# A change to a kernel

A Trainium2 kernel in Tile. Each change is traced through the code before it is run; then its result is given, and at the end why.

## The inputs

From the reference program:

~~~python
D_MODEL = 1024
BATCH = 1
SEQ = 512
DEPTH = 2
HEAD_DIM = 64
N_Q_HEADS = 8
N_KV_HEADS = 2
GQA_GROUP = N_Q_HEADS // N_KV_HEADS
WINDOW = 128
ROPE_THETA = 10000.0
RET_HEADS = 4
RET_QK_DIM = 128
RET_V_DIM = 2 * RET_QK_DIM
RET_CHUNK = 128
RET_THETA = 10000.0
D_FF = 4 * D_MODEL
EPS = 1e-6
ATT_Q = N_Q_HEADS * HEAD_DIM
ATT_KV = N_KV_HEADS * HEAD_DIM
RET_QK = RET_HEADS * RET_QK_DIM
RET_V = RET_HEADS * RET_V_DIM
SPLIT_SIZES = (ATT_Q, ATT_KV, ATT_KV, RET_QK, RET_QK, RET_V, RET_V, D_MODEL, D_MODEL)
W_IN = sum(SPLIT_SIZES)
SPLIT_POINTS = tuple(int(v) for v in np.cumsum(SPLIT_SIZES)[:-1])
GRID_W = 64
CTX_LEN = 256
D_MIX = D_MODEL
D_MLSTM = D_MIX // 2
D_NA = D_MIX - D_MLSTM
H_MLSTM = D_MLSTM // HEAD_DIM
H_NA = D_NA // HEAD_DIM
N_GATE = 4 * H_MLSTM
D_IN = 4 * D_MLSTM + 3 * D_NA + N_GATE
MLSTM_CHUNK = 64
NA_ROWS_MAX = 8
NA_COLS = 16
D_FF_2 = 4 * D_MODEL
N_MOD = 6
ROPE_BASE = 10000.0
F_BIAS_LO = 3.0
F_BIAS_HI = 6.0
_drawn_inputs = setup_inputs
def setup_inputs(seed=0):
    out = dict(first_inputs(seed))
    for name, value in second_inputs(seed + 1).items():
        if name != "x":
            out[name + "_2"] = value
    return out
def setup_inputs(seed=0):
    import zlib
    import numpy as np
    out = dict(_drawn_inputs(seed))
    spreads = {}
    factors = {'sinks': 6.938,
     'norm1_g_2': 5.777,
     'mlstm_norm_g_2': 8.0,
     'rpb_2': 8.0,
     'norm2_g_2': 4.381,
     'final_g_2': 2.844}
    for name, (base, spread) in spreads.items():
        noise = np.random.default_rng([zlib.crc32(name.encode()), seed]).standard_normal(out[name].shape)
        drawn = base * np.exp(spread * noise) if base else spread * noise
        out[name] = jnp.asarray(drawn.astype(out[name].dtype))
    for name, factor in factors.items():
        out[name] = (out[name] * factor).astype(out[name].dtype)
    return out
~~~

## The kernel

This version passes the check below. Parts that the changes do not touch are left out, as marked.

~~~python
import itertools
import numpy as np
import concourse.bass as bass
from concourse import mybir
F32 = mybir.dt.float32
F32R = mybir.dt.float32r
AF = mybir.ActivationFunctionType
ALU = mybir.AluOpType
AX = mybir.AxisListType
PSUM = bass.MemoryType.PSUM
NEG = -1.0e30
EPS = 1e-6
T = 512
D = 1024
KT = 8
# ... lines 16 to 26 left out
    rope = np.stack([np.cos(ang), np.sin(ang) * sgn[:, None]], 1)
# ... lines 28 to 55 left out
    for pr in range(4):
# ... lines 57 to 75 left out
def woven(main, nmain, side, nside):
    j = 0
    for i, _ in enumerate(main):
        while side is not None and j * nmain < (i + 1) * nside:
            j += 1
            if next(side, StopIteration) is StopIteration:
                side = None
        yield
    if side is not None:
        yield from side
def weave(main, nmain, side, nside):
    run(woven(main, nmain, side, nside))
def run(*gens):
    for g in gens:
        for _ in g:
            pass
def mesh(*parts):
    order = sorted(((i + 0.5) / n, k) for k, (_, n) in enumerate(parts) for i in range(n))
    for _, k in order:
        next(parts[k][0], None)
def staged(n, *stages):
    for i in range(n + len(stages) - 1):
        for d in reversed(range(len(stages))):
            if 0 <= i - d < n:
                stages[d](i - d)
        yield
def chain(*gens):
    for g in gens:
        yield from g
class Net:
# ... lines 106 to 108 left out
        self.A = A
# ... lines 110 to 112 left out
    def mark(self, label):
        if self.marks is not None:
            self.marks.append((self.nc.next_id(), label))
# ... lines 116 to 122 left out
    def t(self, pool, shape, dt=F32, tag=None, bufs=None):
        tag = tag or self.nm("t")
        kw = {} if bufs is None else {"bufs": bufs}
        return pool.tile(shape, dt, name=self.nm(tag), tag=tag, **kw)
    def u(self, n=T, dt=F32):
        return self.t(self.up, [128, T], dt, "u")[:, :n]
    def ps(self, tag):
        return self.t(self.pp[tag], [128, 512], F32, tag)
# ... lines 131 to 143 left out
    def split(self, src, n=T, into=None):
        nc = self.nc
        hi, lo = into or self.pair(n)
        nc.scalar.activation(hi, src, AF.Copy)
        nc.vector.tensor_tensor(lo, src, hi.bitcast(F32), op=ALU.subtract)
        return hi, lo
    def scaled_split(self, src, g):
        nc = self.nc
        hi, lo = self.pair(T)
        nc.scalar.activation(hi, src, AF.Copy, scale=g)
        nc.vector.scalar_tensor_tensor(lo, src, g, hi.bitcast(F32), op0=ALU.mult, op1=ALU.subtract)
        return hi, lo
    def w_load(self, ap, kt, cols):
        st = self.t(self.wp, [128, 2048], F32, "wst", 2)
# ... lines 158 to 162 left out
        hi = self.t(self.wp, [128, 1024], F32R, "whi", 3)
        lo = self.t(self.wp, [128, 1024], F32R, "wlo", 3)
# ... lines 165 to 170 left out
        C = ap.shape[1]
        per = 2048 // (kt * 128)
        for c0 in range(0, C, per * 128):
# ... lines 174 to 178 left out
        mm = self.nc.tensor.matmul
        mm(out=ps, lhsT=wh, rhs=xh, start=first, stop=False)
        mm(out=ps, lhsT=wh, rhs=xl, start=False, stop=False)
        mm(out=ps, lhsT=wl, rhs=xh, start=False, stop=last)
    def gemm_t(self, w, xs, n, kt, order=None):
        wh, wl = w
        ps = self.ps("g")[:, :n]
        order = list(order or range(kt))
# ... lines 187 to 189 left out
    def products(self, ap, xs, n, kt, sink, order=None):
        for i, w in enumerate(self.w_tiles(ap, kt)):
            sink(i, self.gemm_t(w, xs, n, kt, order))
            yield
    def tok_products(self, ap, xs, nb, evac):
        cols = ap.shape[1]
        kper = 1024 // cols
        ws = []
        for k0 in range(0, KT, kper):
            v = self.w_load(ap[k0 * 128 : (k0 + kper) * 128, :], kper, cols)
            ws.append(self.w_split(v, kper, cols))
        mm = self.nc.tensor.matmul
# ... lines 202 to 212 left out
    def sq_acc(self, acc, src, first, n=T):
# ... lines 214 to 231 left out
    def tok_sums(self, ps, accs, nb):
        mm = self.nc.tensor.matmul
        for b in range(nb):
            for i, a in enumerate(accs):
                mm(out=ps[:, b : b + 1], lhsT=a[:, b * 128 : (b + 1) * 128], rhs=self.ones[:, 0:1],
                   start=i == 0, stop=i == len(accs) - 1)
# ... lines 238 to 244 left out
        nb = n // 128
        ps = self.ps("t")
# ... lines 247 to 249 left out
        src = col
# ... lines 251 to 255 left out
        row = self.u(n)
# ... lines 257 to 273 left out
        src = self.packed(n)
        xs = []
# ... lines 276 to 290 left out
    def rotate(self, ps, cos, sin, kind, scale=1.0):
        nc = self.nc
        z, zs = self.u(), self.u()
        nc.scalar.activation(z, ps, AF.Copy, scale=scale)
        self.swap_dma(zs, z, kind)
        nc.vector.tensor_tensor(z, z, cos, op=ALU.mult)
        nc.gpsimd.tensor_tensor(zs, zs, sin, op=ALU.mult)
        nc.vector.tensor_tensor(z, z, zs, op=ALU.add)
        return z
# ... lines 300 to 302 left out
        src = z[p0 : p0 + 64]
        nc.scalar.activation(h2[0:64], src, AF.Copy)
        nc.scalar.activation(h2[64:128], src, AF.Copy)
        same = h2[p0 : p0 + 64].bitcast(F32)
# ... lines 307 to 309 left out
    def query_stack(self, z, p0, n, perm=None):
        nc = self.nc
        qs = self.u(n, F32R)
        o = 64 - p0
        src = z[p0 : p0 + 64]
        a, b = qs[p0 : p0 + 64], qs[o : o + 64]
        if perm is not None:
            src, a, b = perm(src, False), perm(a, True), perm(b, True)
        nc.scalar.activation(a, src, AF.Copy)
        nc.vector.tensor_tensor(b, src, a.bitcast(F32), op=ALU.subtract)
        return qs
    def consts(self):
        nc, A = self.nc, self.A
        cp = self.cp
        self.ident = self.t(cp, [128, 128])
        nc.sync.dma_start(out=self.ident, in_=A["c_id"])
        self.ones = self.t(cp, [128, 1])
        nc.gpsimd.memset(self.ones, 1.0)
    def attention(self, zq, zk, av, sink8, ao):
# ... lines 329 to 335 stand in the diff
            qs[p] = [self.query_stack(zq[p], 64 * j, T) for j in range(2)]
        def scores(i):
# ... lines 338 to 345 stand in the diff
            nb = 1 if b == 0 else 2
# ... lines 347 to 366 stand in the diff
            pt = self.ps("t")
            for c in range(nb):
                for j in range(2):
                    nc.tensor.transpose(pt[:, (2 * c + j) * 128 : (2 * c + j + 1) * 128],
                                        ss[:, j, c * 128 : (c + 1) * 128], self.ident)
            P = self.u()
            if i % 2 == 0:
                nc.scalar.activation(P[:, : 256 * nb], pt[:, : 256 * nb], AF.Copy)
            else:
                V.tensor_copy(P[:, : 256 * nb], pt[:, : 256 * nb])
# ... lines 377 to 401 stand in the diff
        for jb in range(4):
            n = T - 128 * jb
            ps = self.ps("s")
            js = slice(128 * jb, 128 * jb + 128)
# ... lines 406 to 410 left out
        rs, sq = [], []
        for e in range(2):
# ... lines 413 to 416 left out
            r, s = self.u(), self.u()
            nc.scalar.activation(r, ps, AF.Copy)
# ... lines 419 to 427 stand in the diff
        for e in range(2):
            nc.gpsimd.tensor_tensor(rs[e], rs[e], gt[e], op=ALU.mult)
# ... lines 430 to 439 left out
        nc.vector.tensor_tensor(z, ps, row, op=ALU.mult)
# ... lines 441 to 446 left out
        nc.vector.tensor_tensor(z, ps, row, op=ALU.mult)
        nc.scalar.activation(z, z, AF.Sigmoid)
        return z
    def mlp(self, w1, w2, xs, n, done, parts=4):
# ... lines 451 to 462 left out
        nc, A = self.nc, self.A
# ... lines 464 to 493 left out
        _, row = self.rms_end(acc)
# ... lines 495 to 502 left out
    def hybrid(self, l, acc, hs, gm, sink8):
        nc, A = self.nc, self.A
        w_in = A["w_in"][l]
        self.mark(f"z{l}")
        col, row = self.rms_end(acc)
# ... lines 508 to 514 left out
        av = self.t(self.bp, [128, 4, 128], F32, "av", 1)
# ... lines 516 to 518 left out
        def projections():
            for h in range(4):
                for o in (768, 1280):
                    yield from self.products(
                        w_in[:, o + 128 * h : o + 128 * h + 128], hs, T, KT,
                        lambda i, ps: qk.append(self.split(self.rotate(ps, rot[:, 2], rot[:, 3], 1))))
                v = self.t(self.bp, [128, 4, 256], F32, "rv", 4)
                vs.append(v)
                yield from self.tok_products(
                    w_in[:, 1792 + 256 * h : 2048 + 256 * h], hs, 4,
# ... lines 529 to 535 stand in the diff
            return self.products(w_in[:, 2816 + 256 * h : 3072 + 256 * h], hs, T, KT,
                                 lambda i, ps: gates.append(self.silu_gate(ps, row)))
# ... lines 538 to 548 left out
        mx = []
# ... lines 550 to 568 left out
        xs = self.get_x(self.xd)
        acc = self.u()
        hs = []
# ... lines 572 to 576 left out
        _, r2 = self.rms_end(acc, square=True)
# ... lines 578 to 606 left out
        nc, A = self.nc, self.A
        self.vc = self.t(self.cp, [128, 2, 128])
        rows = self.u()
# ... lines 610 to 613 left out
        for i, nm in enumerate(("norm1_g_2", "norm2_g_2")):
# ... lines 615 to 618 left out
        ps = self.ps("t")
# ... lines 620 to 628 left out
        self.mods = [self.t(self.cp, [128, 48, 2]) for _ in range(2)]
    def modulation(self, l):
        nc, A = self.nc, self.A
# ... lines 632 to 660 left out
    def modulate(self, xs, acc, mod, which, c, n, hs):
        nc = self.nc
        _, row = self.rms_end(acc, n=n)
        sh = lambda k: mod[:, 24 * which + k, c : c + 1]
        sc = lambda k: mod[:, 24 * which + 8 + k, c : c + 1]
        if n != T:
            h = self.t(self.hp, [128, KT, 2, n], F32R, "hc", 1)
        yield
        for k in range(KT):
            t = self.u(n)
            nc.scalar.activation(t, xs[k], AF.Copy, scale=sc(k))
            (nc.gpsimd if k % 2 else nc.vector).tensor_tensor(t, t, row, op=ALU.mult)
            hi, lo = self.pair(n) if n == T else (h[:, k, 0], h[:, k, 1])
            nc.scalar.activation(hi, t, AF.Identity, bias=sh(k))
            nc.vector.scalar_tensor_tensor(lo, t, sh(k), hi.bitcast(F32), op0=ALU.add, op1=ALU.subtract)
            hs.append((hi, lo))
            yield
    def gate_weights(self, w_in, l):
        nc, A = self.nc, self.A
        raw = self.u(256).rearrange("p (k c) -> p k c", k=KT)
        nc.sync.dma_start(out=raw, in_=w_in[:, 3584:3616].rearrange("(k p) c -> p k c", p=128))
        st = self.t(self.wp, [128, 2048], F32, "wst", 2)[:, :1024].rearrange("p (k c) -> p k c", k=KT)
# ... lines 683 to 685 left out
        bias = self.t(self.bp, [128, 1], F32, "gb", 2)
# ... lines 687 to 693 left out
        nch = n // 128
        V = nc.vector
        row = lambda: self.u(n)[0:64]
# ... lines 697 to 703 left out
        nc.scalar.activation(e, e, AF.Exp, scale=-1.0)
        s = row()
        V.tensor_scalar(s, e, 2.0, None, op0=ALU.add)
        V.reciprocal(s, s)
        V.tensor_tensor(s, s, e, op=ALU.mult)
        V.tensor_tensor(e, s, s, op=ALU.mult)
# ... lines 710 to 714 left out
        V.scalar_tensor_tensor(p, p, 1.0, s, op0=ALU.add, op1=ALU.mult)
        V.tensor_scalar(fz, fz, 0.0, None, op0=ALU.min)
# ... lines 717 to 726 left out
        V.tensor_tensor_scan(m[fw], fz[fw], ig[fw], i_fw, op0=ALU.add, op1=ALU.max)
        V.tensor_tensor_scan(m[bw, ::-1], fz[bw, ::-1], ig[bw, ::-1], i_bw, op0=ALU.add, op1=ALU.max)
        V.tensor_tensor_scan(b[fw], rst[fw], fz[fw], 0.0, op0=ALU.mult, op1=ALU.add)
# ... lines 730 to 732 left out
        V.tensor_tensor(a, b, m, op=ALU.subtract)
# ... lines 734 to 750 left out
        V.tensor_tensor(g(tmp), g(a), mb(0), op=ALU.add)
# ... lines 752 to 763 left out
        dr = self.t(self.dp, [2, 64, T])
# ... lines 765 to 768 left out
    def gate_cols(self, rows, n):
        nc = self.nc
        V = nc.vector
        nch = n // 128
        dr, mend, e1, e2, we = rows
        cols = self.t(self.bp, [128, 4, 4, 2, 8], F32, "gcols", 2)
# ... lines 775 to 787 left out
        wc = self.t(self.bp, [128, 8, 4], F32, "wc", 2)
        V.tensor_copy(wc[:, :, 0:nch], psw[:, 0 : 8 * nch].rearrange("p (i c) -> p i c", c=nch))
        return dr, cols, wc, mend
    def states(self, s, n, C, st):
        nc = self.nc
        V = nc.vector
        km, va = s["km"], s["va"]
        _, cols, wc, _ = s["gates"]
# ... lines 796 to 802 stand in the diff
                nc.tensor.transpose(ps[:, 128 * c : 128 * c + 128], km[p][:, 128 * c : 128 * c + 128], self.ident)
            kt[p] = self.u(n)
            nc.scalar.activation(kt[p], ps[:, :n], AF.Copy)
            hs = slice(2 * p, 2 * p + 2)
            vw[p] = [self.t(self.bp, [128, 4, 2, 65], F32, "vw", 3) for _ in range(2)]
            for d in range(2):
# ... lines 809 to 835 stand in the diff
        V = nc.vector
# ... lines 837 to 862 stand in the diff
                for h in range(2):
                    r = 32 * e + 2 * p + h
                    nc.sync.dma_start(out=wb[64 * h : 64 * h + 64], in_=dr[1, r : r + 1, :n].broadcast_to([64, n]))
                V.tensor_tensor(wb, wb, qm[p], op=ALU.mult)
# ... lines 867 to 914 stand in the diff
        nch = n // 128
        nh = 2 * nch
        hv = H.rearrange("p (h e) -> p h e", e=64)
        wide = lambda ap: ap.unsqueeze(2).broadcast_to([128, nh, 64])
        mu, var, rs = [self.t(self.bp, [128, 8], F32, tag, 2)[:, :nh] for tag in ("mu", "var", "hrs")]
        V.tensor_reduce(mu, hv, axis=AX.X, op=ALU.add)
        V.tensor_scalar(mu, mu, -1.0 / 64, None, op0=ALU.mult)
        V.tensor_tensor(hv, hv, wide(mu), op=ALU.add)
        sq = self.u(n)
        nc.scalar.activation(sq, H, AF.Square)
        V.tensor_reduce(var, sq.rearrange("p (h e) -> p h e", e=64), axis=AX.X, op=ALU.add)
        for c in range(nch):
            cs = slice(128 * c, 128 * c + 128)
            nc.gpsimd.tensor_tensor(H[:, cs], H[:, cs], so[c][:, 128 * p : 128 * p + 128], op=ALU.mult)
        self.rstd_cols(rs, var, 64)
        V.tensor_tensor(hv, hv, wide(rs), op=ALU.mult)
    def out_gate(self, w, hs, n, l, so):
        nc = self.nc
        mg = self.u()
        nc.sync.dma_start(out=mg, in_=self.A["mlstm_norm_g_2"][l].unsqueeze(0).broadcast_to([128, T]))
        so += [self.u() for _ in range(n // 128)]
        for c0 in range(0, T, 256):
            cs = slice(c0, c0 + 256)
            def sink(b, ps):
                nc.scalar.activation(so[b][:, cs], ps, AF.Sigmoid)
                nc.gpsimd.tensor_tensor(so[b][:, cs], so[b][:, cs], mg[:, cs], op=ALU.mult)
            yield from self.tok_products(w[:, 1536 + c0 : 1792 + c0], hs, n // 128, sink)
    def proj(self, w, hs, n, res, scale=1.0):
        src = self.packed(n)
        def sink(i, ps):
            res.append(next(src))
            self.nc.scalar.activation(res[-1], ps, AF.Copy, scale=scale)
        return self.products(w, hs, n, KT, sink)
# ... lines 948 to 985 stand in the diff
            h, b = divmod(i, 2)
            if i == 0:
# ... lines 988 to 1005 stand in the diff
            for c in range(2):
                nc.tensor.transpose(pt[:, 128 * c : 128 * c + 128], P[:, 128 * c : 128 * c + 128], self.ident)
            PT = units[i] = self.u(256)
# ... lines 1009 to 1028 stand in the diff
        rp = self.A["rpb_pad"]
        for qr in range(8):
            off = rp[l, h, qr, 0:1].offset
            src = bass.AP(rp.tensor, off, [[1, 16], [47, 8], [1, 32]])
# ... lines 1033 to 1036 left out
        for c0, w in ((16, 16), (8, 8), (8, 8), (0, 16), (16, 16), (0, 16), (8, 8), (16, 8)):
# ... lines 1038 to 1041 left out
    def na_x(self, l, zq, zk, V, zkc, vc, ys):
        nc = self.nc
        mm = nc.tensor.matmul
        grid = lambda ap: ap.rearrange("p (r c) -> p r c", c=64)
        def perm(ap, out):
            if out:
                return ap.rearrange("p (b r c) -> p r b c", b=4, r=8)
            return ap.rearrange("p (r b c) -> p r b c", r=8, b=4)
        def patch(ap, v0, v1):
            ap = grid(ap)
            if v1 < 3:
                return [(256, ap[:, :, 16 * v0 + 8 : 16 * v0 + 40].rearrange("p r (j c) -> p j r c", j=2))]
# ... lines 1054 to 1060 stand in the diff
                        self.query_stack(zq[p], p0, T, perm), self.bias_table(l, h))
        def scores(i):
            h, b = divmod(i, 4)
            o, v0, v1 = blocks[b]
            if i == 0:
# ... lines 1066 to 1079 stand in the diff
                mm(out=S[:, c : c + n], lhsT=lq, rhs=hi, start=True, stop=False)
                mm(out=S[:, c : c + n], lhsT=lq, rhs=lo, start=False, stop=True)
                c += n
            nc.vector.tensor_tensor_reduce(S[:, 256:512], S[:, 256:512], tb[:, o : o + 256], 1.0, mx[:, 0:1],
# ... lines 1084 to 1090 stand in the diff
            for c in range(4):
                nc.tensor.transpose(pt[:, 128 * c : 128 * c + 128], P[:, 128 * c : 128 * c + 128], self.ident)
            PT = units[i] = self.u()
            nc.scalar.activation(PT[:, 0:224], pt[:, 0:224], AF.Copy)
# ... lines 1095 to 1116 stand in the diff
        def sink(i, ps):
            z = self.u()
# ... lines 1119 to 1135 left out
        for c0 in range(0, T, 256):
            yield from self.tok_products(w[:, c0 : c0 + 256], hs, 2,
                                         lambda b, ps: nc.scalar.activation(v[b][:, c0 : c0 + 256], ps, AF.Copy))
    def ctx_na_proj(self, l, hs, s, need_out=True):
# ... lines 1140 to 1145 left out
    def gates(self, l, hs, n, m0):
        gw, bias = self.gate_weights(self.A["w_in_2"][l], l)
        rows = []
        steps = self.gate_rows(self.gemm_t(gw, hs, n, KT), bias, n, m0, rows)
        next(steps)
        return rows, steps
    def ctx_ml_proj(self, l, hs, s, need_out=True):
        w = self.A["w_in_2"][l]
        rows, steps = self.gates(l, hs, 256, None)
        yield
        s["km"], s["qm"] = [], []
        yield from woven(chain(self.proj(w[:, 512:1024], hs, 256, s["km"]), self.v_aug(w[:, 1024:1536], hs, 256, s)),
                         3, steps, 3)
        s["gates"] = self.gate_cols(rows, 256)
        if need_out:
            yield from self.proj(w[:, 0:512], hs, 256, s["qm"], 0.125)
    def x_proj(self, l, hs, s, m0, so):
        nc = self.nc
# ... lines 1164 to 1189 stand in the diff
        def add(m, ps):
            V.scalar_tensor_tensor(xs[m], ps, mod[:, 16 + m, c : c + 1], xs[m], op0=ALU.mult, op1=ALU.add)
            self.sq_acc(acc, xs[m], m == 0, n)
        return acc, self.products(self.A["w_out_2"][l], ys, n, KT, add, [4, 5, 6, 7, 0, 1, 2, 3])
    def mlp2(self, l, xs, hs, mod, c, n, acc, parts):
        V = self.nc.vector
# ... lines 1196 to 1200 left out
    def ctx_start(self):
        nc = self.nc
        self.cacc = self.u(256)
        src = self.packed(256)
        xc = []
        for k, ps in self.transposes(self.load_tokens(self.A["ctx_2"][0], 256), 256):
# ... lines 1207 to 1211 left out
        self.hc = []
        yield from self.modulate(xc, self.cacc, self.mods[0], 0, 1, 256, self.hc)
    def second_block(self, xs, acc):
        C = 256
# ... lines 1216 to 1221 stand in the diff
            ymc, ync, soc = [], [], []
            w = self.A["w_in_2"]
            self.mark("ctxna0")
# ... lines 1225 to 1261 stand in the diff
            xacc = self.u()
            mesh((self.mlp2(0, xs, hx, mods[0], 0, T, xacc, 4), 65), (self.modulate(xc, cacc, mods[1], 0, 1, C, hc), 10))
            self.mark("ctx1")
            sc, stc, sx = {}, {}, {}
# ... lines 1266 to 1287 stand in the diff
            run(g)
            self.mark("xmlp1")
            xacc = self.u()
            run(self.mlp2(1, xs, hx, mods[1], 0, T, xacc, 4))
            self.mark("end")
            _, row = self.rms_end(xacc)
# ... lines 1294 to 1297 left out
    def mix_in(self, l, ys):
        xs = self.get_x(self.xd)
        acc, g = self.mix_out(l, xs, ys, self.mods[l], 0, T)
        run(g)
        hx = []
# ... lines 1303 to 1308 left out
        P = self.pool
# ... lines 1310 to 1333 left out
~~~

## The check

Each version is built for the chip and then run in the instruction-level simulator with its race detector on. The run must end, and the outputs must be finite and agree with the reference within bounds. A version can fail by a data race, a semaphore race, a deadlock, NaN or inf, wrong values, a read of memory that it has not written, or a refusal by the build. The simulator fills memory that was never written with NaN and refuses most reads of bytes that still belong to an earlier tile. Tile gives a tile its slot at its first write; tiles of one tag take their slots in the order in which the code first writes them, while other ready work may be reordered; a deadlock over slots is found when the kernel is built.

## Change 1, to the kernel above

~~~diff
--- before.py
+++ after.py
@@ -329,7 +329,7 @@
         nc = self.nc
         V = nc.vector
         mm = nc.tensor.matmul
-        keys, qs, pairs, units = {}, {}, {}, {}
+        keys, qs, outs, units = {}, {}, {}, {}
         def prep(p):
             if p % 2 == 0:
                 keys[p // 2] = self.key_pairs(zk, 64 * (p // 2), T)
@@ -338,8 +338,6 @@
             p, b = divmod(i, 4)
             if i == 0:
                 prep(0)
-            if b == 0:
-                pairs[p] = [self.t(self.bp, [128, 4, 2], F32, tag, 3) for tag in ("mx", "den")]
             if b == 2 and p < 3:
                 prep(p + 1)
             kh, kl = keys[p // 2]
@@ -347,20 +345,26 @@
             nk = 128 * nb
             k0 = (b + 1 - nb) * 128
             S = self.ps("s").rearrange("p (j k) -> p j k", j=2)
-            mx, den = pairs[p][:2]
+            mx, den, nm = [self.t(self.bp, [128, 2], F32, tag, 4) for tag in ("mx", "den", "nm")]
             ss = self.u().rearrange("p (j k) -> p j k", j=2)
-            nm = self.t(self.bp, [128, 2], F32, "nm", 3)
             for j in range(2):
                 lq = qs[p][j][:, b * 128 : (b + 1) * 128]
                 mm(out=S[:, j, :nk], lhsT=lq, rhs=kh[:, k0 : k0 + nk], start=True, stop=False)
                 mm(out=S[:, j, :nk], lhsT=lq, rhs=kl[:, k0 : k0 + nk], start=False, stop=True)
+            s8 = sink8[:, 2 * p : 2 * p + 2]
             for j in range(2):
                 V.tensor_tensor_reduce(ss[:, j, :nk], S[:, j, :nk], self.band[:, 256 - nk :], 1.0,
-                                       sink8[:, 2 * p + j : 2 * p + j + 1], ALU.add, ALU.max, mx[:, b, j : j + 1])
-            V.tensor_scalar(nm, mx[:, b], -0.125, None, op0=ALU.mult)
+                                       s8[:, j : j + 1], ALU.add, ALU.max, mx[:, j : j + 1])
+            V.tensor_scalar(nm, mx, -0.125, None, op0=ALU.mult)
+            V.tensor_tensor(mx, s8, mx, op=ALU.subtract)
             for j in range(2):
                 nc.scalar.activation(ss[:, j, :nk], ss[:, j, :nk], AF.Exp, bias=nm[:, j : j + 1], scale=0.125,
-                                     accum_out=den[:, b, j : j + 1])
+                                     accum_out=den[:, j : j + 1])
+            nc.scalar.activation(mx, mx, AF.Exp, scale=0.125)
+            V.tensor_tensor(den, den, mx, op=ALU.add)
+            V.reciprocal(den, den)
+            nc.scalar.activation(ss[:, 0, :nk], ss[:, 0, :nk], AF.Copy, scale=den[:, 0:1])
+            V.tensor_scalar(ss[:, 1, :nk], ss[:, 1, :nk], den[:, 1:2], None, op0=ALU.mult)
             units[i] = (nb, k0, ss)
         def turn(i):
             nb, k0, ss = units[i]
@@ -377,25 +381,17 @@
             units[i] = (nb, k0, P)
         def values(i):
             p, b = divmod(i, 4)
-            nb, k0, P = units[i]
+            nb, k0, P = units.pop(i)
             if b == 0:
-                pairs[p].append(self.na_pair())
-            po = pairs[p][2]
+                outs[p] = self.ps("o")
             g = 64 * (p // 2)
-            for j in range(2):
-                for c in range(nb):
-                    mm(out=po[:, b, j], lhsT=P[:, (2 * c + j) * 128 : (2 * c + j + 1) * 128],
-                       rhs=av[:, k0 // 128 + c, g : g + 64], start=c == 0, stop=c == nb - 1)
+            for c in range(nb):
+                for j in range(2):
+                    mm(out=outs[p][64 * j : 64 * j + 64, 128 * b : 128 * b + 128], lhsT=av[:, k0 // 128 + c, g : g + 64],
+                       rhs=P[:, (2 * c + j) * 128 : (2 * c + j + 1) * 128], start=c == 0, stop=c == nb - 1)
             if b == 3:
-                mx, den, _ = pairs[p]
-                V.tensor_tensor(mx, sink8[:, 2 * p : 2 * p + 2].unsqueeze(1).broadcast_to([128, 4, 2]), mx, op=ALU.subtract)
-                nc.scalar.activation(mx, mx, AF.Exp, scale=0.125)
-                V.tensor_tensor(den, den, mx, op=ALU.add)
-                pairs[p] = self.na_norm(po, den, 4)
-        def finish(i):
-            if i % 4 == 3:
-                self.na_finish(pairs[i // 4], 4, None, ao)
-        return staged(16, scores, turn, values, finish)
+                ao.append(self.split(outs[p]))
+        return staged(16, scores, lambda i: None, turn, lambda i: None, values)
     def retention(self, h, q, k, v, gate, rt):
         nc = self.nc
         sm = []
@@ -419,9 +415,11 @@
             nc.scalar.activation(s, ps, AF.Square)
             rs.append(r)
             sq.append(s)
+            if e:
+                nc.vector.tensor_tensor(s, s, sq[0], op=ALU.add)
             yield
         ps = self.ps("o")
-        self.tok_sums(ps, sq, 4)
+        self.tok_sums(ps, sq[1:], 4)
         col = self.t(self.sp, [128, 4], F32, "rc", 2)
         self.rstd_cols(col, ps[:, 0:4], 256)
         gt = gate()
@@ -529,7 +527,7 @@
                     lambda b, ps: nc.scalar.activation(v[:, b], ps, AF.Copy, scale=col[:, b : b + 1]))
         ao = []
         self.mark(f"att{l}")
-        weave(projections(), 24, self.attention(z[:4], z[4], av, sink8, ao), 19)
+        weave(projections(), 24, self.attention(z[:4], z[4], av, sink8, ao), 20)
         self.mark(f"ret{l}")
         rt, gates, sg = [], [], []
         def ret_gates(h):
@@ -796,7 +794,8 @@
         nch = n // 128
         if st is not None:
             new = st["C"] = self.t(self.bp, [128, 4, 2, 65], F32, "C", 1)
-        kt, vw, St = {}, {}, {}
+        kt, vw = {}, {}
+        rows = [(slice(64 * h, 64 * h + 64), slice(65 * h, 65 * h + 65)) for h in range(2)]
         def turn(p):
             ps = self.ps("t")
             for c in range(nch):
@@ -809,27 +808,28 @@
                 nc.gpsimd.tensor_tensor(vw[p][d][:, 0:nch], va[:, :, hs],
                                         cols[:, 0:nch, 2, d, hs].unsqueeze(3).broadcast_to([128, nch, 2, 65]), op=ALU.mult)
         def chain_(p):
-            S = St[p] = self.t(self.bp, [128, 2, 4, 65], F32, "St", 2)
+            S = self.sb[p % 2]
             for d in range(2):
-                s0 = 0 if d == 0 else nch - 1
-                if C is None:
-                    nc.gpsimd.memset(S[:, d, s0], 0.0)
-                else:
-                    nc.gpsimd.tensor_copy(S[:, d, s0], C[:, p, d])
+                order = list(range(nch)) if d == 0 else list(range(nch - 1, -1, -1))
+                for r, e in rows:
+                    if C is None:
+                        nc.gpsimd.memset(S[r, d, order[0], e], 0.0)
+                    else:
+                        nc.gpsimd.tensor_copy(S[r, d, order[0], e], C[r, p, d])
                 ps = self.ps("t")
                 for c in range(nch):
                     for h in range(2):
                         nc.tensor.matmul(out=ps[64 * h : 64 * h + 64, 65 * c : 65 * c + 65],
                                          lhsT=kt[p][:, 128 * c + 64 * h : 128 * c + 64 * h + 64], rhs=vw[p][d][:, c, h],
                                          start=True, stop=True)
-                order = list(range(nch)) if d == 0 else list(range(nch - 1, -1, -1))
                 for i, c in enumerate(order if st is not None else order[:-1]):
-                    dst = S[:, d, order[i + 1]] if i < nch - 1 else new[:, p, d]
-                    V.scalar_tensor_tensor(dst, S[:, d, c], wc[:, 2 * p + d, c : c + 1], ps[:, 65 * c : 65 * c + 65],
-                                           op0=ALU.mult, op1=ALU.add)
-        return turn, chain_, St
+                    for r, e in rows:
+                        dst = S[r, d, order[i + 1], e] if i < nch - 1 else new[r, p, d]
+                        V.scalar_tensor_tensor(dst, S[r, d, c, e], wc[r, 2 * p + d, c : c + 1], ps[r, 65 * c : 65 * c + 65],
+                                               op0=ALU.mult, op1=ALU.add)
+        return turn, chain_
     def mlstm_states(self, s, n, st):
-        turn, chain_, _ = self.states(s, n, None, st)
+        turn, chain_ = self.states(s, n, None, st)
         return staged(4, turn, chain_)
     def mlstm(self, s, n, C, st, so, ys):
         nc = self.nc
@@ -837,26 +837,30 @@
         km, qm, vaug = s["km"], s["qm"], s["va"]
         dr, cols, _, _ = s["gates"]
         nch = n // 128
-        g = lambda ap: ap.rearrange("p (c t) -> p c t", t=128)
-        turn_k, chain_, St = self.states(s, n, C, st)
+        per = nch
+        turn_k, chain_ = self.states(s, n, C, st)
         qw, Ws, Ss, Hs = {}, {}, {}, {}
         idle = lambda i: None
+        def at(i):
+            return i // per, i % per // 2 * 2, i % 2
         def weights(i):
-            p, j, d = i // 4, i // 2 % 2, i % 2
-            h = 2 * p + j
-            r = 32 * d + h
-            W = Ws[i] = self.u(n)
-            nc.sync.dma_start(out=W, in_=dr[0, r : r + 1, :n].broadcast_to([128, n]))
-            nc.gpsimd.tensor_tensor(g(W), g(W), self.tri[:, d].unsqueeze(1).broadcast_to([128, nch, 128]), op=ALU.add)
-            for c in range(nch):
-                cs = slice(128 * c, 128 * c + 128)
-                nc.scalar.activation(W[:, cs], W[:, cs], AF.Exp, bias=cols[:, c, 0, d, h : h + 1])
-            if i % 4 == 0:
+            p, c0, d = at(i)
+            r = 32 * d + 2 * p
+            W = Ws[i] = self.u().rearrange("p (j c t) -> p j c t", j=2, c=2)
+            for j in range(2):
+                nc.sync.dma_start(out=W[:, j].rearrange("p c t -> p (c t)"),
+                                  in_=dr[0, r + j : r + j + 1, 128 * c0 : 128 * c0 + 256].broadcast_to([128, 256]))
+            wf = W.rearrange("p j c t -> p (j c) t")
+            nc.gpsimd.tensor_tensor(wf, wf, self.tri[:, d].unsqueeze(1).broadcast_to([128, 4, 128]), op=ALU.add)
+            for j in range(2):
+                for c in range(2):
+                    nc.scalar.activation(W[:, j, c], W[:, j, c], AF.Exp, bias=cols[:, c0 + c, 0, d, 2 * p + j : 2 * p + j + 1])
+            if i % per == 0:
                 turn_k(p)
         def prepare(i):
-            if i % 4:
+            p, c0, d = at(i)
+            if i % per:
                 return
-            p = i // 4
             qw[p] = []
             for e in range(2):
                 wb = self.u(n)
@@ -867,48 +871,52 @@
                 qw[p].append(wb)
             chain_(p)
         def scores(i):
-            p, j, d = i // 4, i // 2 % 2, i % 2
-            p0 = 64 * j
+            p, c0, d = at(i)
             if d == 0:
-                S = Ss[i] = self.ps("s")
-                for c in range(nch):
-                    cs = slice(128 * c, 128 * c + 128)
-                    nc.tensor.matmul(out=S[:, cs], lhsT=km[p][p0 : p0 + 64, cs], rhs=qm[p][p0 : p0 + 64, cs], start=True, stop=True)
-            V.tensor_tensor(Ws[i], Ws[i], Ss[i - d][:, :n], op=ALU.mult)
+                S = Ss[i] = [self.ps("s") for _ in range(2)]
+                for c in range(2):
+                    for j in range(2):
+                        cs = slice(128 * (c0 + c), 128 * (c0 + c) + 128)
+                        nc.tensor.matmul(out=S[j][:, 128 * c : 128 * c + 128],
+                                         lhsT=km[p][64 * j : 64 * j + 64, cs], rhs=qm[p][64 * j : 64 * j + 64, cs],
+                                         start=True, stop=True)
+            W = Ws[i].rearrange("p j c t -> p j (c t)")
+            for j in range(2):
+                V.tensor_tensor(W[:, j], W[:, j], Ss[i - d][j][:, 0:256], op=ALU.mult)
         def outs(i):
-            p, j, d = i // 4, i // 2 % 2, i % 2
-            h, p0 = 2 * p + j, 64 * j
+            p, c0, d = at(i)
             W = Ws.pop(i)
-            o = self.ps("t")[:, : 65 * nch].rearrange("p (c e) -> p c e", e=65)
-            for c in range(nch):
-                cs = slice(128 * c, 128 * c + 128)
-                nc.tensor.matmul(out=o[:, c], lhsT=W[:, cs], rhs=vaug[:, c, h], start=True, stop=False)
-                nc.tensor.matmul(out=o[:, c], lhsT=qw[p][d][p0 : p0 + 64, cs], rhs=St[p][p0 : p0 + 64, d, c], start=False, stop=True)
-            den = self.t(self.bp, [128, 4], F32, "mden", 3)[:, :nch]
-            V.scalar_tensor_tensor(den, o[:, :, 64], -1.0, cols[:, 0:nch, 3, d, h], op0=ALU.mult, op1=ALU.max)
-            V.tensor_tensor(den, den, o[:, :, 64], op=ALU.max)
+            o = self.ps("t")[:, 0:260].rearrange("p (c j e) -> p c j e", c=2, j=2)
+            for c in range(2):
+                nc.tensor.matmul(out=o[:, c].rearrange("p j e -> p (j e)"), lhsT=qw[p][d][:, 128 * (c0 + c) : 128 * (c0 + c) + 128],
+                                 rhs=self.sb[p % 2][:, d, c0 + c], start=True, stop=False)
+                for j in range(2):
+                    nc.tensor.matmul(out=o[:, c, j], lhsT=W[:, j, c], rhs=vaug[:, c0 + c, 2 * p + j], start=False, stop=j == 1)
+            den = self.t(self.bp, [128, 2, 2], F32, "mden", 3)
+            V.scalar_tensor_tensor(den, o[:, :, :, 64], -1.0, cols[:, c0 : c0 + 2, 3, d, 2 * p : 2 * p + 2], op0=ALU.mult, op1=ALU.max)
+            V.tensor_tensor(den, den, o[:, :, :, 64], op=ALU.max)
             V.reciprocal(den, den)
-            rb = den.unsqueeze(2).broadcast_to([128, nch, 64])
-            if i % 4 == 0:
+            rb = den.unsqueeze(3).broadcast_to([128, 2, 2, 64])
+            if i % per == 0:
                 Hs[p] = self.u(n)
-            H = Hs[p].rearrange("p (c j e) -> p c j e", j=2, e=64)
-            dst = H[:, :, j]
+            dst = Hs[p][:, 128 * c0 : 128 * c0 + 256].rearrange("p (c j e) -> p c j e", j=2, e=64)
             if d == 0:
-                V.tensor_tensor(dst, o[:, :, 0:64], rb, op=ALU.mult)
+                V.tensor_tensor(dst, o[:, :, :, 0:64], rb, op=ALU.mult)
             else:
-                tv = self.u(n)[:, : 64 * nch].rearrange("p (c e) -> p c e", e=64)
-                V.tensor_tensor(tv, o[:, :, 0:64], rb, op=ALU.mult)
+                tv = self.u(256).rearrange("p (c j e) -> p c j e", j=2, e=64)
+                V.tensor_tensor(tv, o[:, :, :, 0:64], rb, op=ALU.mult)
                 nc.gpsimd.tensor_tensor(dst, dst, tv, op=ALU.add)
-            if i % 4 == 3:
+            if i % per == per - 1:
                 self.head_norm(Hs[p], p, so, n)
         def turn(i):
-            if i % 4 != 3:
+            if i % per != per - 1:
                 return
+            p = i // per
             ps = self.ps("t")
             for c in range(nch):
-                nc.tensor.transpose(ps[:, 128 * c : 128 * c + 128], Hs[i // 4][:, 128 * c : 128 * c + 128], self.ident)
+                nc.tensor.transpose(ps[:, 128 * c : 128 * c + 128], Hs[p][:, 128 * c : 128 * c + 128], self.ident)
             ys.append(self.split(ps[:, :n], n))
-        return staged(16, weights, prepare, scores, idle, outs, idle, idle, turn)
+        return staged(4 * per, weights, prepare, scores, idle, outs, idle, idle, turn)
     def head_norm(self, H, p, so, n):
         nc = self.nc
         V = nc.vector
@@ -948,38 +956,32 @@
     def v_aug(self, w, hs, n, st):
         nc = self.nc
         nch = n // 128
-        va = st["va"] = self.t(self.bp, [128, nch, 8, 65], F32, f"va{nch}", 1)
+        va = st["va"] = self.t(self.bp, [128, 4, 8, 65], F32, "va", 1)[:, :nch]
         nc.gpsimd.memset(va[:, :, :, 64:65], 1.0)
         for c0 in range(0, T, 256):
             yield from self.tok_products(
                 w[:, c0 : c0 + 256], hs, nch,
                 lambda b, ps: nc.scalar.activation(va[:, b, c0 // 64 : c0 // 64 + 4, 0:64],
                                                    ps.rearrange("p (h e) -> p h e", e=64), AF.Copy))
-    def na_pair(self, tag="o"):
-        return self.ps(tag).rearrange("p (b j e) -> p b j e", j=2, e=64)
-    def na_norm(self, po, den, nb):
-        V = self.nc.vector
-        V.reciprocal(den[:, 0:nb], den[:, 0:nb])
-        ot = self.u(128 * nb)
-        V.tensor_tensor(ot.rearrange("p (b e) -> p b e", e=64), po[:, 0:nb].rearrange("p b j e -> p (b j) e"),
-                        den[:, 0:nb].rearrange("p b j -> p (b j)").unsqueeze(2).broadcast_to([128, 2 * nb, 64]), op=ALU.mult)
-        return ot
-    def na_finish(self, ot, nb, perm, ys):
-        nc = self.nc
-        n = 128 * nb
-        pt = self.ps("t")
-        for b in range(nb):
-            nc.tensor.transpose(pt[:, 128 * b : 128 * b + 128], ot[:, 128 * b : 128 * b + 128], self.ident)
+    def na_finish(self, po, n, perm, ys):
+        nc = self.nc
         hi, lo = self.pair(n)
-        src = pt[:, :n]
-        a, b_, s = (hi, lo, src) if perm is None else (perm(hi, False), perm(lo, False), perm(src, True))
+        src = po[:, :n]
+        a, b, s = (hi, lo, src) if perm is None else (perm(hi, False), perm(lo, False), perm(src, True))
         nc.scalar.activation(a, s, AF.Copy)
-        nc.vector.tensor_tensor(b_, s, a.bitcast(F32), op=ALU.subtract)
+        nc.vector.tensor_tensor(b, s, a.bitcast(F32), op=ALU.subtract)
         ys.append((hi, lo))
+    def na_scale(self, P, den, on_act):
+        nc = self.nc
+        nc.vector.reciprocal(den, den)
+        if on_act:
+            nc.scalar.activation(P, P, AF.Copy, scale=den)
+        else:
+            nc.vector.tensor_scalar(P, P, den, None, op0=ALU.mult)
     def na_ctx(self, zq, zk, vc, ys):
         nc = self.nc
         mm = nc.tensor.matmul
-        heads, pairs, units = {}, {}, {}
+        heads, outs, units = {}, {}, {}
         def prep(h):
             heads[h] = (self.key_pairs(zk[h // 2], 64 * (h % 2), 256), self.query_stack(zq[h // 2], 64 * (h % 2), 256))
         def scores(i):
@@ -988,18 +990,17 @@
                 prep(0)
             if b == 0 and h < 7:
                 prep(h + 1)
-            if i % 4 == 0:
-                pairs[h // 2] = [self.t(self.bp, [128, 4, 2], F32, "nden", 3)]
             (kh, kl), qs = heads[h]
             S = self.ps("s")[:, 0:256]
             lq = qs[:, 128 * b : 128 * b + 128]
             mm(out=S, lhsT=lq, rhs=kh, start=True, stop=False)
             mm(out=S, lhsT=lq, rhs=kl, start=False, stop=True)
-            mx = self.t(self.bp, [128, 2], F32, "nmx", 3)[:, 0:1]
+            mx, den = [self.t(self.bp, [128, 2], F32, tag, 4)[:, 0:1] for tag in ("nmx", "nden")]
             nc.vector.tensor_reduce(mx, S, axis=AX.X, op=ALU.max)
             nc.vector.tensor_scalar(mx, mx, -1.0, None, op0=ALU.mult)
             P = units[i] = self.u(256)
-            nc.scalar.activation(P, S, AF.Exp, bias=mx, accum_out=pairs[h // 2][0][:, b, h % 2 : h % 2 + 1])
+            nc.scalar.activation(P, S, AF.Exp, bias=mx, accum_out=den)
+            self.na_scale(P, den, i % 2)
         def turn(i):
             P = units[i]
             pt = self.ps("t")
@@ -1009,20 +1010,20 @@
             nc.vector.tensor_copy(PT, pt[:, 0:256])
         def values(i):
             h, b = divmod(i, 2)
-            p, j = h // 2, h % 2
-            PT = units.pop(i)
-            if i % 4 == 0:
-                pairs[p].append(self.na_pair())
-            den, po = pairs[p]
+            if h % 2 == 0:
+                return
+            p = h // 2
+            if b == 0:
+                outs[p] = self.ps("o")
+            PT = [units.pop(i - 2), units.pop(i)]
             for c in range(2):
-                mm(out=po[:, b, j], lhsT=PT[:, 128 * c : 128 * c + 128], rhs=vc[c][:, 64 * h : 64 * h + 64],
-                   start=c == 0, stop=c == 1)
-            if i % 4 == 3:
-                pairs[p] = self.na_norm(po, den, 2)
-        def finish(i):
-            if i % 4 == 3:
-                self.na_finish(pairs[i // 4], 2, None, ys)
-        return staged(16, scores, turn, values, finish)
+                for j in range(2):
+                    mm(out=outs[p][64 * j : 64 * j + 64, 128 * b : 128 * b + 128],
+                       lhsT=vc[c][:, 128 * p + 64 * j : 128 * p + 64 * j + 64], rhs=PT[j][:, 128 * c : 128 * c + 128],
+                       start=c == 0, stop=c == 1)
+            if b == 1:
+                self.na_finish(outs[p], 256, None, ys)
+        return staged(16, scores, turn, values)
     def bias_table(self, l, h):
         nc = self.nc
         raw = self.t(self.bp, [128, 8, 32], F32, "braw", 2)
@@ -1054,7 +1055,7 @@
             outer = bass.AP(ap.tensor, ap.offset, [ap.ap[0], [56, 2], [64, 8], [1, 8]])
             return [(128, ap[:, :, 16 * v0 + 8 : 16 * v0 + 24]), (128, outer)]
         blocks = [(0, 0, 3), (256, 0, 1), (256, 1, 2), (512, 2, 3)]
-        heads, pairs, units = {}, {}, {}
+        heads, outs, units = {}, {}, {}
         def prep(h):
             p, p0 = h // 2, 64 * (h % 2)
             heads[h] = (self.key_pairs(zk[p], p0, T), self.key_pairs(zkc[p], p0, 256),
@@ -1066,14 +1067,12 @@
                 prep(0)
             if b == 1 and h < 7:
                 prep(h + 1)
-            if i % 8 == 0:
-                pairs[h // 2] = [self.t(self.bp, [128, 4, 2], F32, "nden", 3)]
             (kh, kl), (ch, cl), qs, tb = heads[h]
             S = self.ps("s")
             lq = qs[:, 128 * b : 128 * b + 128]
             mm(out=S[:, 0:256], lhsT=lq, rhs=ch, start=True, stop=False)
             mm(out=S[:, 0:256], lhsT=lq, rhs=cl, start=False, stop=True)
-            mx = self.t(self.bp, [128, 2], F32, "nmx", 3)
+            mx, den = [self.t(self.bp, [128, 2], F32, tag, 4) for tag in ("nmx", "nden")]
             nc.vector.tensor_reduce(mx[:, 0:1], S[:, 0:256], axis=AX.X, op=ALU.max)
             c = 256
             for (n, hi), (_, lo) in zip(patch(kh, v0, v1), patch(kl, v0, v1)):
@@ -1084,7 +1083,8 @@
                                            ALU.add, ALU.max, mx[:, 1:2])
             nc.vector.tensor_scalar(mx[:, 1:2], mx[:, 1:2], -1.0, None, op0=ALU.mult)
             P = units[i] = self.u()
-            nc.scalar.activation(P, S, AF.Exp, bias=mx[:, 1:2], accum_out=pairs[h // 2][0][:, b, h % 2 : h % 2 + 1])
+            nc.scalar.activation(P, S, AF.Exp, bias=mx[:, 1:2], accum_out=den[:, 0:1])
+            self.na_scale(P, den[:, 0:1], i % 2)
         def turn(i):
             P = units[i]
             pt = self.ps("t")
@@ -1095,22 +1095,21 @@
             nc.vector.tensor_copy(PT[:, 224:512], pt[:, 224:512])
         def values(i):
             h, b = divmod(i, 4)
+            if h % 2 == 0:
+                return
             p = h // 2
-            PT = units.pop(i)
-            if i % 8 == 0:
-                pairs[p].append(self.na_pair())
-            den, po = pairs[p]
-            out = po[:, b, h % 2]
-            hs = slice(64 * h, 64 * h + 64)
+            if b == 0:
+                outs[p] = self.ps("o")
+            PT = [units.pop(i - 4), units.pop(i)]
             _, v0, v1 = blocks[b]
             for c, v in enumerate((vc[0], vc[1], V[v0], V[v1])):
-                mm(out=out, lhsT=PT[:, 128 * c : 128 * c + 128], rhs=v[:, hs], start=c == 0, stop=c == 3)
-            if i % 8 == 7:
-                pairs[p] = self.na_norm(po, den, 4)
-        def finish(i):
-            if i % 8 == 7:
-                self.na_finish(pairs[i // 8], 4, perm, ys)
-        return staged(32, scores, lambda i: None, turn, lambda i: None, values, finish)
+                for j in range(2):
+                    mm(out=outs[p][64 * j : 64 * j + 64, 128 * b : 128 * b + 128],
+                       lhsT=v[:, 128 * p + 64 * j : 128 * p + 64 * j + 64], rhs=PT[j][:, 128 * c : 128 * c + 128],
+                       start=c == 0, stop=c == 3)
+            if b == 3:
+                self.na_finish(outs[p], T, perm, ys)
+        return staged(32, scores, lambda i: None, turn, lambda i: None, values)
     def na_values(self, w, hs, V, c0):
         nc = self.nc
         zs = []
@@ -1164,26 +1163,22 @@
         w = self.A["w_in_2"][l]
         for nm in ("k", "q", "km", "qm"):
             s[nm] = []
+        s["v"] = [self.u() for _ in range(4)]
+        yield from self.proj(w[:, 2560:3072], hs, T, s["k"])
+        for c in (0, 256):
+            yield from self.na_values(w[:, 3072 + c : 3328 + c], hs, s["v"], c)
+        yield from self.proj(w[:, 2048:2560], hs, T, s["q"], 0.125)
         rows, steps = self.gates(l, hs, T, m0)
         yield
-        s["v"] = [self.u() for _ in range(4)]
-        og = self.out_gate(w, hs, T, l, so)
-        for half in range(2):
-            at = lambda c: w[:, c + 256 * half : c + 256 * half + 256]
-            yield from woven(chain(self.proj(at(2560), hs, T, s["k"]),
-                                   self.na_values(at(3072), hs, s["v"], 256 * half),
-                                   self.proj(at(2048), hs, T, s["q"], 0.125)), 1, steps, 1)
-            if half == 0:
-                yield from self.v_aug(w[:, 1024:1536], hs, T, s)
-            rope = [self.u(), self.u()]
-            for i in range(2):
-                nc.sync.dma_start(out=rope[i], in_=self.A["c_axial"][:, i])
-            for nm, c, scale in (("km", 512, 1.0), ("qm", 0, 0.125)):
-                yield from self.products(at(c), hs, T, KT,
-                                         lambda i, ps: s[nm].append(self.rotate(ps, rope[0], rope[1], 0, scale)))
-                if half == 0 and nm == "km":
-                    s["gates"] = self.gate_cols(rows, T)
-            yield from itertools.islice(og, 4)
+        rope = [self.u(), self.u()]
+        for i in range(2):
+            nc.sync.dma_start(out=rope[i], in_=self.A["c_axial"][:, i])
+        turned = lambda c, nm, scale: self.products(
+            w[:, c : c + 512], hs, T, KT, lambda i, ps: s[nm].append(self.rotate(ps, rope[0], rope[1], 0, scale)))
+        yield from woven(chain(turned(512, "km", 1.0), self.v_aug(w[:, 1024:1536], hs, T, s)), 2, steps, 1)
+        s["gates"] = self.gate_cols(rows, T)
+        yield from turned(0, "qm", 0.125)
+        yield from self.out_gate(w, hs, T, l, so)
     def mix_out(self, l, xs, ys, mod, c, n):
         V = self.nc.vector
         acc = self.u(n)
@@ -1216,6 +1211,9 @@
         with self.pool("b2") as self.bp:
             self.tri = self.const_load("c_tri", [128, 2, 128])
             self.win = self.const_load("c_win", [128, 768])
+            self.sb = [self.t(self.bp, [128, 2, 4, 130]) for _ in range(2)]
+            for b in self.sb:
+                self.nc.gpsimd.memset(b, 0.0)
             mods = self.mods
             hc = self.hc
             sc, stc = {}, {}
@@ -1225,37 +1223,33 @@
             hx = []
             mesh((self.ctx_na_proj(0, hc, sc), 12), (self.final_norm(xs, acc, hx), 19))
             na = self.na_ctx(sc["q"], sc["k"], sc["v"], ync)
-            mesh((chain(self.ctx_ml_proj(0, hc, sc), self.out_gate(w[0], hc, C, 0, soc)), 17), (na, 12))
-            self.mark("xa0")
+            mesh((chain(self.ctx_ml_proj(0, hc, sc), self.out_gate(w[0], hc, C, 0, soc)), 17), (na, 18))
+            run(na)
+            self.mark("xna0")
             sx = {}
             ym, yn, so = [], [], []
-            mc = self.mlstm(sc, C, None, stc, soc, ymc)
             pr = self.x_proj(0, hx, sx, sc["gates"][3], so)
-            mesh((pr, 15), (na, 7), (mc, 23))
-            run(na, mc)
-            self.mark("xb0")
+            mesh((pr, 12), (self.mlstm(sc, C, None, stc, soc, ymc), 16))
             xc = self.get_x(self.cd, C)
             cacc, g = self.mix_out(0, xc, ymc + ync, mods[0], 1, C)
-            na = self.na_x(0, sx["q"], sx["k"], sx["v"], sc["k"], sc["v"], yn)
-            mesh((pr, 4), (g, 8), (na, 13))
             run(g)
             self.put_x(xc, self.cd)
-            self.mark("xc0")
+            self.mark("xnab0")
+            na = self.na_x(0, sx["q"], sx["k"], sx["v"], sc["k"], sc["v"], yn)
+            mesh((pr, 25), (na, 36))
+            run(pr, na)
+            self.mark("xml0")
             ml = self.mlstm(sx, T, stc["C"], None, so, ym)
-            mesh((pr, 10), (ml, 8))
-            mesh((pr, 4), (na, 12))
             hc = []
             xc = self.get_x(self.cd, C)
-            mesh((pr, 4), (na, 6), (ml, 4), (self.modulate(xc, cacc, mods[0], 1, 1, C, hc), 10))
-            run(pr)
+            run(self.modulate(xc, cacc, mods[0], 1, 1, C, hc))
             cacc = self.u(C)
             cm = self.mlp2(0, xc, hc, mods[0], 1, C, cacc, 8)
-            self.mark("xd0")
-            mesh((cm, 70), (na, 7), (ml, 12))
-            run(na, ml)
+            mesh((cm, 84), (ml, 24))
+            run(ml)
             self.mark("xout0")
             xs, hx, g = self.mix_in(0, ym + yn)
-            mesh((cm, 58), (g, 10))
+            mesh((cm, 44), (g, 10))
             run(cm)
             self.mark("xmlp0")
             hc = []
@@ -1266,22 +1260,19 @@
             ym, yn, so = [], [], []
             hx = []
             mesh((chain(self.ctx_na_proj(1, hc, sc, False), self.ctx_ml_proj(1, hc, sc, False)), 18),
-                 (self.modulate(xs, xacc, mods[1], 0, 0, T, hx), 10))
+                 (self.modulate(xs, xacc, mods[1], 0, 0, T, hx), 18))
             self.put_x(xs, self.xd)
-            self.mark("xa1")
+            self.mark("xna1")
             pr = self.x_proj(1, hx, sx, sc["gates"][3], so)
-            mesh((pr, 7), (self.mlstm_states(sc, C, stc), 6))
-            self.mark("xb1")
+            mesh((pr, 12), (self.mlstm_states(sc, C, stc), 6))
+            self.mark("xnab1")
             na = self.na_x(1, sx["q"], sx["k"], sx["v"], sc["k"], sc["v"], yn)
-            mesh((pr, 12), (na, 13))
-            self.mark("xc1")
+            mesh((pr, 17), (na, 28))
+            self.mark("xml1")
             ml = self.mlstm(sx, T, stc["C"], None, so, ym)
-            mesh((pr, 10), (ml, 8))
-            mesh((pr, 4), (na, 12))
-            mesh((pr, 4), (na, 6), (ml, 4))
+            mesh((pr, 8), (na, 4), (ml, 6))
             run(pr)
-            self.mark("xd1")
-            mesh((na, 7), (ml, 12))
+            mesh((na, 4), (ml, 18))
             run(na, ml)
             self.mark("xout1")
             xs, hx, g = self.mix_in(1, ym + yn)
~~~

### Trace

Step 1. Hunks in order.
- `attention`: `pairs` becomes `outs`. `mx`, `den` and `nm` become [128,2] per unit with 4 buffers. Normalisation moves before the transpose, the value product writes channels on partitions, and there are five stages.
- `retention`: `sq[0]` is added into the second square tile, and `tok_sums` gets one tile. The weave count goes 19 to 20.
- `states`/`mlstm`: `St` gives way to the persistent block-diagonal `self.sb[p % 2]`. A unit is now (pair, two chunks, direction). Two "s" banks per unit pair.
- `v_aug`: one tag "va" with one buffer for both lengths.
- `na_ctx`, `na_x`: probabilities are scaled early, heads paired in `values`. `na_finish` loses its transposes and `na_scale` is new.
- `x_proj` is reordered; `second_block` adds `self.sb` and new mesh counts.

Step 2. Attention scores. Is `mx` overwritten before `nm` reads it? `V.tensor_scalar(nm, mx, -0.125, ...)` is written before `V.tensor_tensor(mx, s8, mx, ...)`, and Tile tracks that overwrite. The exponentials fill `den`, then exp((sink8-max)/8) is added and inverted: the old formula, per unit. `AF.Copy` with an AP scale already stands in `scale=col[:, b : b + 1]`. The operands are SBUF [128,1] columns, legal for ScalarE and VectorE.

Step 3. Attention values. For i=0, nb=1: j=0 writes `outs[0][0:64, 0:128]` and j=1 writes `[64:128, 0:128]`, each with start and stop. For i=5 (p=1, b=1), nb=2: the order is c0j0, c0j1, c1j0, c1j1. Does the start of j=1 clear the open sum of j=0? The Trainium skill's PSUM page says that the clear covers the bank only on the quadrants written; j=0 owns quadrants 0–1 and j=1 owns 2–3. Both have K=128, so these are column tiles, not row tiles. A later b clears bits, not data, and earlier blocks are complete. Row 64j+e matches what the old transposes gave, so `ao` keeps its layout. At i=15, `ao.append(self.split(outs[3]))` ends the four entries. 16 units and 5 stages give 20 yields.

Step 4. Retention. `s` at e=1 holds both squares after the add; `sq[1:]` has that one tile, and `start` and `stop` are both true. The sum is unchanged.

Step 5. Is every byte of `self.sb` written before a matmul reads all 130 columns? `memset(b, 0.0)` covers both tiles when "b2" opens. `chain_` writes only `S[r, d, c, e]`: rows 0–63 with columns 0–64, rows 64–127 with columns 65–129. Off-diagonal blocks therefore stay zero. In each VectorE update `S[r]`, `wc[r]` and `ps[r]` start at one partition (0 or 64), and only `ps` is PSUM. With nch=4, d=1, order 3,2,1,0: block 3 takes C, then 2, 1, 0 follow. With nch=2 only chunks 0 and 1 are written and read.

Step 6. Could `chain_(p+2)` overwrite the buffer before `outs` of pair p is written in the code? Context: per=2. `outs(2p+1)` runs at tick 2p+5, and `prepare(2p+4)` also at tick 2p+5. `staged` walks `reversed(range(len(stages)))`, so depth 4 precedes depth 1. The read comes first and Tile holds the write behind it. With per=4, the last `outs` is at tick 4p+7 against `prepare` at 4p+9. The context instance is exhausted (15 yields, 16 nexts) before the x instance starts.

Step 7. `outs` product. c=0: 130 columns with start, then two 65-column additions. c=1 then starts at columns 130–259 in the same bank; c=0 is already complete, so losing its bits costs nothing. `stop` is set only for j=1; the skill says last_mm has no effect on accumulation. `qw` with the block-diagonal state gives each head its own columns. `o[:, :, :, 64]`, `cols[:, c0:c0+2, 3, d, 2p:2p+2]` and `den` are all [128,2,2].

Step 8. `scores` has K=64 with row tiles at 0 and 64. Do they share a bank? `S[j]` is a separate `self.ps("s")` for each j, so the row tiles hit different banks, as the skill requires. Unit map for n=512: i=0..3 give (c0,d) = (0,0),(0,1),(2,0),(2,1); i=15 gives p=3, c0=2, d=1. Can holding two "s" tiles until the d=1 unit close a slot cycle? The d=1 multiplications need only `W`, first written two ticks earlier, so a neighbour waiting for "s" does not hold them. The number of "s" buffers is left out.

Step 9. "va" with one buffer. x `v_aug` must not come between context writes and reads. x_proj's first 12 yields are k 4, values 2+2, q 4; `pr` stops at 12, before gates and `v_aug`. (The two `na_values` yields agree with the old total 15+4+10+4+4=37 and the new 12+25.) The context mlstm ends in that mesh. In layer 1, `mlstm_states` needs 5 nexts and gets 6, also beside `pr`,12. No overlap.

Step 10. Pairing in `na_x`. values(4), head 1, b=0: pops units 0 and 4, both already replaced by `turn` (tick 6 for unit 4, values at tick 8). Middle: i=13 pops 9 and 13. i=31 pops 27 and 31. Columns `128p+64j` select head 2p+j. In `na_ctx`, i=2 pops 0 and 2; the turn of 2 is at tick 3, values at 4. Starts for j=0 and 1 are again in separate quadrants. `perm(hi, False)` and `perm(src, True)` keep their roles.

Step 11. Do the held PT tiles overfill tag "u"? About four more stay live than before, while the layer-0 overlap of `na`, `ml` and `modulate` goes. The buffer count is left out, so nothing printed shows a cycle.

Step 12. Names before reads. `ml` in layer 1 is built after 29 nexts of `pr`: 13, woven 12, qm 4. `woven` drains `steps` before `gate_cols`, so `s["gates"]` and `s["va"]` exist. The remaining 8 are `out_gate`; `head_norm` first runs on the eighth next of `ml`, after 6 and `run(pr)`. Layer 0 runs `pr` out first. `cm`: 84+44 = 70+58.

Step 13. Space in "b2": `sb` adds 2·4160=8320 bytes; `St` gives back 2·2080 and the smaller va 4160. The balance is only the extra small buffers, tens of bytes; the full total is left out.

Step 14. No fault was found. The riskiest new access is the 130-column read of `self.sb[p % 2]`, closed by `self.nc.gpsimd.memset(b, 0.0)` and the reversed stage order. What remains is slot counts in unprinted lines for "u" and "s". The forecast is a pass.

Verdict before the run: it passes the check (chance of passing: 80 in 100).

### Result

The version passed the check.

## Why change 1 passed

A near version failed with a data race:

~~~text
PsumBankConflict: PSUM bank conflict (core 0): PE WRITE(s_2645_14370) and the earlier PE WRITE(s_2645_14370) both use PSUM bank 3, partitions 0-31, and nothing orders them: the earlier instruction is PE instruction #8536 and engine PE is only synchronized with PE instructions through #8505. PSUM collision: two Tensor Engine matmuls from different row tiles (stationary operands at SBUF partitions 0 and 64, tiling mode 64x128) write the same PSUM bank quadrant (partitions 0-127 and 0-127) without ordering. The PE array runs different row tiles of one tiling mode concurrently; on trn2 this is NRT error 1004 (PSUM_COLLISION) at 4 or more fp32 columns per matmul and silently wrong sums at 1-2 col [cut]
~~~

From that version to this one:

~~~diff
--- before.py
+++ after.py
@@ -874,13 +874,14 @@
             p, c0, d = at(i)
             if d == 0:
-                S = Ss[i] = self.ps("s")
-                for j in range(2):
-                    for c in range(2):
+                S = Ss[i] = [self.ps("s") for _ in range(2)]
+                for c in range(2):
+                    for j in range(2):
                         cs = slice(128 * (c0 + c), 128 * (c0 + c) + 128)
-                        nc.tensor.matmul(out=S[:, 128 * (2 * j + c) : 128 * (2 * j + c) + 128],
+                        nc.tensor.matmul(out=S[j][:, 128 * c : 128 * c + 128],
                                          lhsT=km[p][64 * j : 64 * j + 64, cs], rhs=qm[p][64 * j : 64 * j + 64, cs],
                                          start=True, stop=True)
-            W = Ws[i].rearrange("p j c t -> p (j c t)")
-            V.tensor_tensor(W, W, Ss[i - d], op=ALU.mult)
+            W = Ws[i].rearrange("p j c t -> p j (c t)")
+            for j in range(2):
+                V.tensor_tensor(W[:, j], W[:, j], Ss[i - d][j][:, 0:256], op=ALU.mult)
         def outs(i):
             p, c0, d = at(i)
@@ -891,5 +892,5 @@
                                  rhs=self.sb[p % 2][:, d, c0 + c], start=True, stop=False)
                 for j in range(2):
-                    nc.tensor.matmul(out=o[:, c, j], lhsT=W[:, j, c], rhs=vaug[:, c0 + c, 2 * p + j], start=False, stop=True)
+                    nc.tensor.matmul(out=o[:, c, j], lhsT=W[:, j, c], rhs=vaug[:, c0 + c, 2 * p + j], start=False, stop=j == 1)
             den = self.t(self.bp, [128, 2, 2], F32, "mden", 3)
             V.scalar_tensor_tensor(den, o[:, :, :, 64], -1.0, cols[:, c0 : c0 + 2, 3, d, 2 * p : 2 * p + 2], op0=ALU.mult, op1=ALU.max)
~~~

The easiest place to break is the `scores` stage of `mlstm`. Each product there contracts 64 rows, with `lhsT=km[p][64 * j : 64 * j + 64, cs]`, so j=0 and j=1 are row tiles at SBUF partitions 0 and 64. Their outputs cover all 128 PSUM partitions, so different columns do not separate them.

The PSUM skill page gives the rule: different row tiles must not write one bank and quadrant at once, and TensorE does not order them. The message states the same rule.

The line that keeps it right is `S = Ss[i] = [self.ps("s") for _ in range(2)]`. With `out=S[j][:, 128 * c : 128 * c + 128]`, each row tile has its own [128,512] fp32 tile, which is one bank. The two products left in a bank (c=0 and c=1) share a row tile and follow queue order.

The near version took one `self.ps("s")` and wrote `S[:, 128 * (2 * j + c) : ...]`. Its message names both writes on `s_2645_14370`, bank 3, stationary operands at partitions 0 and 64: exactly that pair of heads.

The kernel before the change made one "s" tile per head, with a fixed `p0`, so no one "s" tile took writes from both row tiles.

On a chip. No chip run of this version is shown, and a pass in the simulator leaves that open.

The trace in hindsight. The forecast was right. Step 8 decided it: it asked whether row tiles 0 and 64 share a bank and closed the question with the separate `self.ps("s")` for each j. Step 14 ranked the `self.sb` read as riskier, which the near run does not bear out.

Recounted: 20 yields in attention, 15 in the context `mlstm`, 36 in `na_x`, 37 for `x_proj`, 96 for `cm`, 8320 bytes for `sb`.

The split of the 37 in steps 9 and 12 leans on left-out parts of `na_values`, `tok_products` and `gate_rows`. Steps 8, 11 and 13 left the slot counts of "s" and "u" and the full space total open; the pass settles that the build found room and no slot deadlock.

To carry over. When a change puts several heads of a matmul into one unit, list the start partition of each stationary operand with K below 128, and check that products from different row tiles of one tiling mode go to different PSUM banks or quadrants, or have a wait or an explicit drain between them, since disjoint columns of one bank quadrant do not separate them.
